# A change to a kernel

A Trainium2 kernel in Tile. Each change is traced through the code before it is run; then its result is given, and at the end why.

## The inputs

From the reference program:

~~~python
D_MODEL = 2048
BATCH = 1
SEQ = 256
DEPTH = 2
RMS_EPS = 1e-6
Q_BLOCK = 128
SSD_HEADS = 32
SSD_HEAD_DIM = 64
SSD_WIDTH = SSD_HEADS * SSD_HEAD_DIM
SSD_GROUPS = 4
SSD_STATE = 128
SSD_CONV = 4
SSD_CHUNK = 128
SSD_CONV_CH = SSD_WIDTH + 2 * SSD_GROUPS * SSD_STATE
MLA_HEADS = 16
MLA_Q_RANK = 512
MLA_KV_RANK = 512
MLA_NOPE = 128
MLA_ROPE = 64
MLA_V = 128
MLA_WIDTH = MLA_HEADS * MLA_V
ROPE_THETA = 10000.0
SB_HEADS = 16
SB_HEAD_DIM = 128
SB_WIDTH = SB_HEADS * SB_HEAD_DIM
FFN_HIDDEN = -(-(8 * D_MODEL) // (3 * 256)) * 256
IN_SPLITS = (SSD_WIDTH, SSD_CONV_CH, SSD_HEADS, MLA_Q_RANK, MLA_KV_RANK, MLA_ROPE)
IN_WIDTH = sum(IN_SPLITS)
IN_OFFSETS = tuple(int(v) for v in np.cumsum(IN_SPLITS)[:-1])
MIX_WIDTH = SSD_WIDTH + MLA_WIDTH
N_EVEN = (DEPTH + 1) // 2
N_ODD = DEPTH // 2
kernel_name = 'hybrid_ssd_mla_stickbreaking_block'
_drawn_inputs = setup_inputs
def setup_inputs(seed: int = 0) -> dict:
    key = jax.random.key(seed)
    ks = jax.random.split(key, 24)
    f32 = jnp.float32
    def dense(k, shape, fan_in):
        return jax.random.normal(k, shape, f32) * fan_in ** -0.5
    def gain(k, shape):
        return 1.0 + 0.02 * jax.random.normal(k, shape, f32)
    dt0 = jnp.exp(jax.random.uniform(ks[6], (N_EVEN, SSD_HEADS), f32, math.log(1e-3), math.log(1e-1)))
    return {
        'x': jax.random.normal(ks[0], (BATCH, SEQ, D_MODEL), f32),
        'mix_norm': gain(ks[1], (DEPTH, D_MODEL)),
        'ffn_norm': gain(ks[2], (DEPTH, D_MODEL)),
        'w_in': dense(ks[3], (N_EVEN, D_MODEL, IN_WIDTH), D_MODEL),
        'conv_w': dense(ks[4], (N_EVEN, SSD_CONV, SSD_CONV_CH), SSD_CONV),
        'conv_b': 0.02 * jax.random.normal(ks[5], (N_EVEN, SSD_CONV_CH), f32),
        'dt_bias': dt0 + jnp.log(-jnp.expm1(-dt0)),
        'a_log': jnp.log(jax.random.uniform(ks[7], (N_EVEN, SSD_HEADS), f32, 1.0, 16.0)),
        'd_skip': gain(ks[8], (N_EVEN, SSD_HEADS)),
        'ssd_norm': gain(ks[9], (N_EVEN, SSD_WIDTH)),
        'q_norm': gain(ks[10], (N_EVEN, MLA_Q_RANK)),
        'kv_norm': gain(ks[11], (N_EVEN, MLA_KV_RANK)),
        'w_uq': dense(ks[12], (N_EVEN, MLA_Q_RANK, MLA_HEADS * (MLA_NOPE + MLA_ROPE)), MLA_Q_RANK),
        'w_ukv': dense(ks[13], (N_EVEN, MLA_KV_RANK, MLA_HEADS * (MLA_NOPE + MLA_V)), MLA_KV_RANK),
        'w_out_even': dense(ks[14], (N_EVEN, MIX_WIDTH, D_MODEL), MIX_WIDTH),
        'w_qkv': dense(ks[15], (N_ODD, D_MODEL, 3 * SB_WIDTH), D_MODEL),
        'w_out_odd': dense(ks[16], (N_ODD, SB_WIDTH, D_MODEL), SB_WIDTH),
        'w_gate': dense(ks[17], (DEPTH, D_MODEL, FFN_HIDDEN), D_MODEL),
        'w_up': dense(ks[18], (DEPTH, D_MODEL, FFN_HIDDEN), D_MODEL),
        'w_down': dense(ks[19], (DEPTH, FFN_HIDDEN, D_MODEL), FFN_HIDDEN),
        'final_norm': gain(ks[20], (D_MODEL,)),
    }
def setup_inputs(seed=0):
    import zlib
    import numpy as np
    out = dict(_drawn_inputs(seed))
    spreads = {}
    factors = {'ffn_norm': 3.23,
     'conv_b': 2.815,
     'd_skip': 26.902,
     'ssd_norm': 17.462,
     'q_norm': 8.0,
     'kv_norm': 8.0,
     'final_norm': 8.228}
    for name, (base, spread) in spreads.items():
        noise = np.random.default_rng([zlib.crc32(name.encode()), seed]).standard_normal(out[name].shape)
        drawn = base * np.exp(spread * noise) if base else spread * noise
        out[name] = jnp.asarray(drawn.astype(out[name].dtype))
    for name, factor in factors.items():
        out[name] = (out[name] * factor).astype(out[name].dtype)
    return out
~~~

## The kernel

This version passes the check below. Parts that the changes do not touch are left out, as marked.

~~~python
from contextlib import ExitStack, contextmanager, nullcontext
import concourse.bass as bass
import concourse.tile as tile
from concourse import mybir
from concourse.masks import make_identity
from concourse._compat import with_exitstack
F32 = mybir.dt.float32
F32R = mybir.dt.float32r
BF16 = mybir.dt.bfloat16
AF = mybir.ActivationFunctionType
ALU = mybir.AluOpType
AX = mybir.AxisListType
P = 128
D = 2048
KD = D // P
S = 256
EPS = 1e-6
SSD_W = 2048
HID = 5632
# ... lines 20 to 41 stand in the diff
    def priority(self, at):
        keep, self.tc.cur_priority = self.tc.cur_priority, at
        yield
        self.tc.cur_priority = keep
    @contextmanager
    def urgent(self):
        traced = self.nc.cur_bb.bb.instructions
        keep, self.tc.cur_priority = self.tc.cur_priority, self.URGENT
        last = traced[-1]
        yield
        self.tc.cur_priority = keep
        n = next(k for k in reversed(range(len(traced))) if traced[k] is last) + 1
        self.pressing.extend((self.parts, ins) for ins in traced[n:]
                             if ins.engine in (mybir.EngineType.Activation, mybir.EngineType.DVE))
# ... lines 56 to 64 stand in the diff
        self.tasks.append(t)
        self.advance(t)
        return t
# ... lines 68 to 74 left out
    def join(self, t):
        while not t["done"]:
            self.advance(t)
    def tick(self):
        self.now += 1
        ready = [t for t in self.tasks if t["wake"] <= self.now]
# ... lines 81 to 111 stand in the diff
    def s2(self, shape, dt=F32):
        return self.ap.tile([P, *shape], dt, name=self.nm("s2"), tag="s2")
    def small(self, shape, tag, dt=F32, bufs=2):
        return self.sp.tile(shape, dt, name=self.nm(tag), tag=tag, bufs=bufs)
# ... lines 116 to 119 left out
    def tr(self, shape):
        return self.ptr.tile([P, *shape], F32, name=self.nm("tr"), tag="tr")
    def at(self, shape):
        return self.ptr.tile([P, *shape], F32, name=self.nm("at"), tag="tr")
# ... lines 124 to 130 stand in the diff
        for j in range(4):
            with self.priority(self.wprio + 1000 * j - 500):
                nc.sync.dma_start(self.xres[:, :, j * 512:(j + 1) * 512],
# ... lines 134 to 147 left out
    def small_loads(self, rows_a, rows_b):
# ... lines 149 to 155 left out
        for r, name in enumerate(("dt_bias", "a_log", "d_skip")):
            nc.gpsimd.dma_start(self.hp[:, r, :], i[name][0:1, :].partition_broadcast(P))
        self.rope = c([P, 2, 2, 32], "rope")
        nc.gpsimd.dma_start(self.rope, i["rope"].rearrange("(t p) c d -> p t c d", p=P))
    def constant_tiles(self, rows_m, rows_a, rows_b):
        nc = self.nc
        c = lambda shape, name, dt=F32: self.cp.tile(shape, dt, name=name)
        self.ident = c([P, P], "ident")
# ... lines 164 to 169 stand in the diff
        nc.gpsimd.memset(self.ones, 1.0)
        self.tri_u = c([P, P], "tri_u")
        nc.gpsimd.affine_select(self.tri_u, self.ones, [[1, P]], ALU.is_ge, 0.0, base=0, channel_multiplier=-1)
# ... lines 173 to 188 left out
    def vectors(self, rows, v):
        m = rows.shape[0]
        pt = self.tr([m])
        self.nc.tensor.transpose(pt, rows, self.ident[:m, :m])
        self.nc.vector.tensor_copy(v, pt)
    def rstd(self, ssq, n):
# ... lines 195 to 200 left out
    def newton(self, v, y, r):
# ... lines 202 to 209 left out
        nc.vector.tensor_scalar(r, r, -0.5, 1.5, op0=ALU.mult, op1=ALU.add)
        nc.vector.tensor_tensor(r, r, y, op=ALU.mult)
# ... lines 212 to 228 stand in the diff
                    self.split(hi, lo, pt)
            else:
                with self.urgent() if rank == self.URGENT else self.priority(rank or self.tc.cur_priority):
                    gk = [g[:, kk:kk + 1] for kk in (2 * k2, 2 * k2 + 1)]
                    for k in range(2):
                        act = self.nc.scalar.activation(hi[:, k], pt[:, k], AF.Copy, scale=gk[k])
                    for k in range(2):
                        dve = self.nc.vector.scalar_tensor_tensor(lo[:, k], pt[:, k], gk[k], hi[:, k].bitcast(F32),
# ... lines 237 to 242 stand in the diff
            yield wait if k2 == 0 else 1
            pt = self.tr([2, S])
            for k in range(2):
                for t in range(2):
                    self.nc.tensor.transpose(pt[:, k, t * P:(t + 1) * P], src(t, 2 * k2 + k), self.ident)
            o = self.s2([2, S])
            self.nc.vector.tensor_copy(o, pt)
            res.append(o)
    def evac(self, ps, func=AF.Copy, scale=None):
        res = []
        for t in range(2):
            o = self.s2([512])
            with self.urgent():
                if scale is None:
                    self.nc.scalar.copy(o, ps[t])
                else:
                    self.nc.scalar.activation(o, ps[t], func, scale=scale[:, t:t + 1])
            res.append(o)
        return res
    def load_split(self, view, nk, n):
        nc = self.nc
        for k0 in range(0, nk, 4):
            k1 = min(nk, k0 + 4)
# ... lines 266 to 285 stand in the diff
    def cols(wd, c0, n=512, r0=0, first=False):
        def view(w, k0, k1):
            step = 2 if first and k0 == 0 else k1 - k0
            for k in range(k0, k1, step):
                yield (w[:, k - k0:k - k0 + step, :n],
                       wd[r0 + k * P:r0 + (k + step) * P, c0:c0 + n].rearrange("(k p) n -> p k n", p=P))
        return view
# ... lines 293 to 302 stand in the diff
            ops = (*xT(k), *w)
            unit(k, 0, *ops)
            if k < nk - stagger:
                unit(k, 1, *ops)
            else:
                held.append((k, ops))
            self.tick()
        if done:
            done(0, ps[0])
        for k, ops in held:
            unit(k, 1, *ops)
        if done:
            done(1, ps[1])
        return ps
    def operand_tile(self, st, k, t):
        return tuple(o[:, t * P:(t + 1) * P] for o in self.pairs(st["xT"])(k))
    def pairs(self, blocks):
        def get(k):
            task, res = blocks[k // 4]
            self.join(task)
# ... lines 323 to 336 stand in the diff
            for t in range(2):
                self.square_sum(x[:, t, j * 512:(j + 1) * 512], st["ssq"][:, t, j:j + 1])
        self.operand_block(st, j, lambda t, k: x[:, t, j * 512 + k * P:j * 512 + (k + 1) * P],
                           g[:, 4 * j:4 * j + 4], squares, 9)
    def norm_begin(self):
        return {"ssq": self.small([P, 2, 4], "ssq"), **self.operand()}
    def norm_end(self, st, n=D):
        for task, _ in st["xT"]:
            self.join(task)
# ... lines 346 to 351 stand in the diff
            if scale is None:
                nc.vector.tensor_tensor(xs, c, xs, op=ALU.add)
            else:
                nc.vector.scalar_tensor_tensor(xs, c, scale[:, t:t + 1], xs, op0=ALU.mult, op1=ALU.add)
# ... lines 356 to 358 left out
    def project_residual(self, st, view, scale=None, done=None):
        nc, x = self.nc, self.xres
        def add(n):
            def take(t, c, s):
                nc.vector.tensor_tensor(s, c, s, op=ALU.add)
                self.add_tile(t, s, n, scale() if scale else None)
            return take
        for n in (0, 2):
            self.pair(st, view(n), view(n + 1), add(n), add(n + 1), self.HALF if n else self.LATE)
            if done:
                done(n)
# ... lines 370 to 376 stand in the diff
            res = []
            for t in range(2):
                yield 2 if t == 0 else 1
                pt = self.tr([4, P])
                for k in range(4):
                    nc.tensor.transpose(pt[:, k], src(t, k), self.ident)
                r = self.s2([4, P])
                with self.urgent():
                    nc.vector.tensor_tensor(r, pt, g.unsqueeze(2).to_broadcast([P, 4, P]),
                                            op=ALU.mult)
                res.append(r)
            if then:
                then()
            yield wait
            self.operand_ready(st, j, res, 1)
        st["xT"].append((self.spawn(gen()), None))
    def operand_ready(self, st, j, res, pace=0):
        nc = self.nc
        nc = self.nc
        st["A"][j] = res
        if len(st["A"]) < 2:
            return
        (a11, a21), (a12, a22) = st["A"][0], st["A"][1]
        sub = lambda o, p, q: nc.vector.tensor_tensor(o, p, q, op=ALU.subtract)
        def paced():
            if not pace:
                return nullcontext()
            return self.tc.issue_after(self.last_split)
        def gen():
            s1, s2, s4 = (self.s2([4, P]) for _ in range(3))
            with paced():
                nc.vector.tensor_tensor(s1, a21, a22, op=ALU.add)
                sub(s2, s1, a11)
            yield pace
            with paced():
                sub(a21, a11, a21)
                sub(s4, a12, s2)
            for n, a in enumerate((a11, a12, a22, s1, s2, a21, s4)):
                yield pace
                hi, lo = self.s2([4, P], F32R), self.s2([4, P], F32R)
                with paced():
                    self.split(hi, lo, a)
                st["S"].append((hi, lo))
        if pace:
            st["paced"] = self.spawn(gen())
        else:
            for _ in gen():
                pass
    def wload(self, view, k0):
# ... lines 426 to 447 stand in the diff
        raw = {}
        def load(*ms):
# ... lines 450 to 453 left out
        b11, b12, b22 = (raw[m] for m in ("b11", "b12", "b22"))
        src = {"M1": b11, "M3": b22, "M7": b12}
        t1, t2 = self.wsum(), self.wsum()
        src["M5"], src["M6"] = t1, t2
        self.join(st["xT"][0][0])
        self.join(st["xT"][1][0])
        if "paced" in st:
            self.join(st["paced"])
        z, p3, p2, p4 = self.banks
        self.banks = [p2, p4, z, p3]
        ps = {n: self.pacc.tile([P, 512], F32, name=self.nm("acc"), tag=b, bufs=1)
              for n, b in (("z", z), ("p3", p3), ("p2", p2), ("p4", p4))}
# ... lines 466 to 475 stand in the diff
                mm(b, lo, wh[:, k])
# ... lines 477 to 483 stand in the diff
                with self.urgent():
                    o = kept[keep] = self.s2([512])
                    self.kept = nc.scalar.copy(o, ps[b]).ins
            with self.urgent():
                for c, q, take, t in (("p2", "M1", left, 0), ("p4", "M7", left, 1), ("z", "M5", right, 1),
                                      ("p3", "M6", right, 0)):
                    if todo[c] == 0 and q in kept:
                        todo[c] = -1
# ... lines 492 to 498 stand in the diff
            if m == "M5":
                self.wsub(t2, b22, t1)
            if m == "M3":
                self.wsub(b12, b22, b12)
            if m == "M6":
                load("b21")
                b21 = src["M2"] = raw["b21"]
                src["M4"] = self.wsum()
                self.wsub(src["M4"], b21, t2)
# ... lines 508 to 514 stand in the diff
                for b in ("z", "p3") if int(m[1]) % 2 else ("p2", "p4"):
                    add(b, x[b in ("z", "p4")], w)
                continue
            add(bank[m], ops(m), w, m if m in ("M1", "M5", "M6", "M7") else None)
    def ffn(self, layer, st, gain_next):
        nc, i = self.nc, self.i
        wg, wu, wd = i["w_gate"][layer], i["w_up"][layer], i["w_down"][layer]
        rstd = None
        h = [None, None]
        def left(t, c, s):
            nonlocal rstd
            if rstd is None:
                rstd = self.norm_end(st)
            nc.vector.tensor_tensor(s, c, s, op=ALU.add)
            nc.scalar.activation(s, s, AF.Silu, scale=rstd[:, t:t + 1])
            h[t] = s
# ... lines 531 to 541 stand in the diff
        act, held = [], []
        for n in range(HID // 512):
            act.append(gate_up(n))
# ... lines 545 to 550 left out
        nst = self.norm_begin()
        for n in range(4):
            if gain_next is None:
                self.final(n, self.pairs(act), self.cols(wd, n * 512, r0=8 * 512), 12)
                continue
            down(act, 8, n)
            self.norm_block(nst, n, gain_next)
        return nst
    def final(self, n, aT, view, nk):
        nc, x = self.nc, self.xres
        if n == 0:
            self.xg = ([], [])
            self.fg = [self.s2([512]) for _ in range(4)]
# ... lines 564 to 570 left out
        def done(t, ps):
# ... lines 572 to 585 left out
            for j in range(4):
# ... lines 587 to 589 left out
                else:
                    nc.scalar.activation(xj, xj, AF.Copy, scale=r)
                (nc.sync if j < 2 else nc.scalar).dma_start(self.out[0, t * P:(t + 1) * P,
                                                                     j * 512:(j + 1) * 512], xj)
        self.project(aT, view, nk, done=done, stagger=8 if n == 3 else 0)
    def stick(self, st):
        nc, i = self.nc, self.i
        wq = i["w_qkv"][0]
        oT, xT, rstd = self.operand(), self.pairs(st["xT"]), None
        for g in range(4):
            qk = []
            for part in range(2):
                ps = self.project(xT, self.cols(wq, part * 2048 + g * 512), KD)
                rstd = rstd or self.norm_end(st)
                raw = self.evac(ps, AF.Copy, rstd)
                res = []
                qk.append((self.spawn(self.transpose_plain(
                    lambda t, k, raw=raw: raw[t][:, k * P:(k + 1) * P], res)), res))
            wts = []
            ws = self.spawn(self.stick_weights(qk, wts))
            ps = self.project(xT, self.cols(wq, 4096 + g * 512), KD)
            v = self.evac(ps, AF.Copy, rstd)
            res = []
            oT["xT"].append((self.spawn(self.stick_out(v, ws, wts, res, g, oT)), res))
        st = self.norm_begin()
        self.project_residual(oT, lambda n: self.cols(i["w_out_odd"][0], n * 512), None,
                              lambda n: self.norm_next(st, n, self.g_ffn[1]))
        return st
    def norm_next(self, st, n, g):
# ... lines 619 to 632 left out
    def stick_out(self, v, ws, wts, res, g, oT):
        nc = self.nc
        o = self.out_tiles(g)
        res.extend(o)
        for h in range(4):
            yield 8 if h == 0 else 2
            self.join(ws)
            w, hs = wts[h], slice(h * P, (h + 1) * P)
            po = self.at([S])
            nc.tensor.matmul(po, v[0][:, hs], w[:, P:3 * P], start=True, stop=False)
            nc.tensor.matmul(po[:, P:S], v[1][:, hs], w[:, 0:P], start=False, stop=True)
            self.out_head(g, o, h, po)
        if g < 2:
            self.operand_ready(oT, g, o, 1)
    def stick_weights(self, qk, res):
        nc = self.nc
        N = 3 * P
        yield 5
        for t, _ in qk:
            self.join(t)
        zs, es, parts = [], [], []
        for h in range(4):
            qT, kT = (r[h // 2][:, h % 2] for _, r in qk)
            pz = self.at([N])
            nc.tensor.matmul(pz[:, P:N], kT[:, 0:P], qT, start=True, stop=True)
            nc.tensor.matmul(pz[:, 0:P], kT[:, P:S], qT[:, P:S], start=True, stop=True)
            z, e = self.s2([N]), self.s2([N])
            nc.scalar.activation(z, pz, AF.Copy, scale=P ** -0.5)
            nc.gpsimd.affine_select(z[:, 0:S], z[:, 0:S], [[0, 2], [1, P]], ALU.is_gt, NEG, base=0,
                                    channel_multiplier=-1)
            nc.scalar.activation(e, z, AF.Abs)
            last = nc.scalar.activation(e, e, AF.Exp, scale=-1.0)
            zs.append(z)
            es.append(e)
            yield 1
        yield 2
        for z, e in zip(zs, es):
# ... lines 670 to 680 stand in the diff
            for m, e in enumerate((eh, el)):
                nc.tensor.matmul(pc[:, 2 * P:N], self.ones_r, e[:, 0:P], start=False, stop=m == 1)
            nc.vector.tensor_tensor(z, z, pc, op=ALU.subtract)
            nc.scalar.activation(z, z, AF.Exp)
            res.append(z)
            yield 2
    def even(self, st):
# ... lines 688 to 694 stand in the diff
            ps = self.project(xT, self.cols(win, OFF_XBC + n * 512, first=n == 4), KD)
            if n == 4:
                self.late_vectors()
                rstd = self.norm_end(st)
            raw = self.evac(ps, AF.Copy, rstd)
# ... lines 700 to 708 left out
        for off, g in ((OFF_CQ, self.g_q), (OFF_CKV, self.g_kv)):
            ps = self.project(xT, self.cols(win, off), KD)
            raw = self.evac(ps, AF.Copy, rstd)
# ... lines 712 to 718 left out
            cT.append((self.spawn(self.transpose_split(
                lambda t, k, raw=raw: raw[t][:, k * P:(k + 1) * P], res, g, 6)), res))
        ssq_u = self.small([P, 2, 4], "ssq")
        uT = self.operand()
        for n in range(4):
            ps = self.project(xT, self.cols(win, OFF_Z + n * 512), KD)
# ... lines 725 to 729 left out
            src, g = lambda t, k, n=n: y[n][t][:, k * P:(k + 1) * P], self.g_ssd[:, 4 * n:4 * n + 4]
            if n < 2:
                self.operand_block(uT, n, src, g)
# ... lines 733 to 742 stand in the diff
            self.mla_group(g, self.pairs(cT[:1]), self.pairs(cT[1:]), oT)
        st = self.norm_begin()
        self.project_residual(oT, lambda n: self.cols(wo, n * 512, r0=SSD_W), None,
                              lambda n: self.norm_next(st, n, self.g_ffn[0]))
        return st
    def dt_and_krope(self, rstd, xT):
# ... lines 749 to 751 left out
        for q in range(4):
            wh, wl = self.s2([4, 96], F32R), self.s2([4, 96], F32R)
            self.split(wh, wl, self.wdt[q])
            whl.append((wh, wl))
        pd = self.at([S])
        for k in range(KD):
            if k % 4 == 0:
                yield 8 if k == 0 else 1
            wh, wl = whl[k // 4][0][:, k % 4], whl[k // 4][1][:, k % 4]
            hi, lo = xT(k)
            nc.tensor.matmul(pd[:96], wh, hi, start=k == 0, stop=False)
            nc.tensor.matmul(pd[:96], wh, lo, start=False, stop=False)
            nc.tensor.matmul(pd[:96], wl, hi, start=False, stop=k == KD - 1)
        dkT = self.s2([S])[:96]
        nc.vector.tensor_copy(dkT, pd[:96])
        yield 2
        pt = self.tr([2, 96])
# ... lines 769 to 774 left out
        v, e, d, s2, q = (self.s2([2, 32]) for _ in range(5))
# ... lines 776 to 781 left out
        nc.vector.tensor_tensor(s2, e, e, op=ALU.mult)
# ... lines 783 to 806 left out
        pt = self.tr([P])
# ... lines 808 to 822 left out
    def apply_rope(self, dst, src, t, h):
# ... lines 824 to 835 left out
        tt(dst[:, :, 32:64], t1, t2, op=ALU.add)
    def conv(self, raw, n, res):
        nc = self.nc
        for k2 in range(2):
            yield (8 if n == 4 else 2) if k2 == 0 else 1
            pt = self.tr([2, S])
            for k in range(2):
                for t in range(2):
                    c = (2 * k2 + k) * P
                    nc.tensor.transpose(pt[:, k, t * P:(t + 1) * P], raw[t][:, c:c + P], self.ident)
            o = self.s2([2, S])
# ... lines 847 to 856 left out
    def cb(self, b, c):
# ... lines 858 to 873 left out
        pt = self.tr([4, P])
# ... lines 875 to 878 left out
    def ssd_group(self, g, conv, cconv, cb, xdt, y):
# ... lines 880 to 904 left out
        xT, cT = conv[1], cconv[1]
        yield 3
        for t in range(2):
            pt = self.tr([512])
# ... lines 909 to 918 left out
        st = self.s2([512])
# ... lines 920 to 933 left out
    def mla_group(self, g, cq, ckv, oT):
# ... lines 935 to 939 left out
            def view(w, k0, k1):
                for k in range(k0, k1):
                    yield (w[:, k - k0, :4 * n].rearrange("p (h c) -> p h c", c=n),
                           wd[:, k, h0:h0 + 4, c0:c0 + n])
# ... lines 944 to 951 left out
        o, left = self.out_tiles(g), [0, 1, 2, 3]
# ... lines 953 to 957 left out
        tasks = [self.spawn(self.mla_head(h, qp, q, k, v, g, o, 2 + 4 * h, done), self.URGENT) for h in range(4)]
        oT["xT"].append((self.spawn(self.wait_all(tasks)), o))
    def wait_all(self, tasks):
# ... lines 961 to 965 left out
        rp, res = self.s2([2, 4, 64]), []
# ... lines 967 to 981 left out
    def mla_head(self, h, qp, q, k, v, g, o, wait, done):
        nc = self.nc
        scale = 192 ** -0.5
        yield wait
        for t, _ in (qp, q, k):
# ... lines 987 to 990 left out
        for q0, q1, c0, ks in ((0, P, 0, P), (P, S, P, S)):
# ... lines 992 to 1008 left out
        pt = self.tr([3 * P])
# ... lines 1010 to 1023 left out
        st = self.norm_begin()
# ... lines 1025 to 1027 left out
        st = self.even(st)
        st = self.ffn(0, st, self.g_mix[1])
        st = self.stick(st)
# ... lines 1031 to 1040 left out
    half = 32
# ... lines 1042 to 1049 left out
    arrays, args = {}, {}
# ... lines 1051 to 1053 left out
        args[name] = nc.dram_tensor(f"in_{name}_dram", a.shape, mybir.dt.from_np(a.dtype), kind="ExternalInput").ap()
# ... lines 1055 to 1059 left out
~~~

## The check

Each version is built for the chip and then run in the instruction-level simulator with its race detector on. The run must end, and the outputs must be finite and agree with the reference within bounds. A version can fail by a data race, a semaphore race, a deadlock, NaN or inf, wrong values, a read of memory that it has not written, or a refusal by the build. The simulator fills memory that was never written with NaN and refuses most reads of bytes that still belong to an earlier tile. Tile gives a tile its slot at its first write; tiles of one tag take their slots in the order in which the code first writes them, while other ready work may be reordered; a deadlock over slots is found when the kernel is built.

## Change 1, to the kernel above

~~~diff
--- before.py
+++ after.py
@@ -20,22 +20,30 @@
 HT = HID // P
 OFF_Z, OFF_XBC, OFF_DT, OFF_CQ, OFF_CKV, OFF_KR = 0, 2048, 5120, 5152, 5664, 6176
 NEG = -1.0e30
+class Slot:
+    def __init__(self, raw, part):
+        self.raw, self.part, self.last, self.readers = raw, part, None, []
+        self.left = self.time = 0
+    def used(self, product, time):
+        self.last, self.time = product.ins, time
+        self.left -= 1
 class Trunk:
     def __init__(self, ctx, tc, ins, out):
         self.tc, self.nc, self.i, self.out = tc, tc.nc, ins, out
         ec = ctx.enter_context
         self.cp = ec(tc.tile_pool(name="const", bufs=1))
         self.sp = ec(tc.tile_pool(name="small", bufs=2))
+        self.dp = ec(tc.tile_pool(name="scratch", bufs=1, space=bass.MemoryType.DRAM))
         self.weight_slots()
         self.ap = ec(tc.tile_pool(name="acts", bufs=42))
         ps = bass.MemoryType.PSUM
         self.pacc = ec(tc.tile_pool(name="pacc", bufs=1, space=ps))
         self.ptr = ec(tc.tile_pool(name="ptr", bufs=4, space=ps))
-        self.dp = ec(tc.tile_pool(name="scratch", bufs=1, space=bass.MemoryType.DRAM))
         self.banks = ["acc0", "acc1", "acc2", "acc3"]
         self.n = self.parts = 0
+        self.cast = None
         self.pressing = []
-        self.now, self.tasks = 0, []
+        self.now, self.clock, self.tasks = 0, 0, []
         self.wprio = 100000
         tc.cur_priority = 10000000
     @contextmanager
@@ -56,9 +64,9 @@
     def after_urgent(self):
         order = ExitStack()
         for part, ins in self.pressing:
-            if part <= self.parts - 3:
+            if part <= self.parts - len(self.slots["wh"]):
                 order.enter_context(self.tc.issue_after(ins))
-        self.pressing = [p for p in self.pressing if p[0] > self.parts - 3]
+        self.pressing = [p for p in self.pressing if p[0] > self.parts - len(self.slots["wh"])]
         return order
     def spawn(self, gen, rank=None):
         t = {"gen": gen, "wake": self.now, "done": False, "rank": rank or self.tc.cur_priority}
@@ -81,31 +89,42 @@
         for t in ready[:2]:
             if not t["done"]:
                 self.advance(t)
-    HIGH, LOW, SUMS = 3, 6, 2
+    HIGH, LOW, SUMS = 4, 6, 2
     def weight_slots(self):
         nc, n = self.nc, self.HIGH + self.LOW + self.SUMS
         base = -(-nc.sbuf_base // 1024) * 1024
-        nc.alloc_sbuf_tensor("arena", [P, n * 2048], F32, align_bytes=1024)
+        nc.alloc_sbuf_tensor("arena", [P, n * 2048 + 4096], F32, align_bytes=1024)
         self.slots = {"wh": [], "w": [], "wsum": []}
         for k in range(n):
             tag = "wh" if k < self.HIGH else "w" if k < self.HIGH + self.LOW else "wsum"
             at = lambda name, shape, dt, o=0: nc.alloc_sbuf_tensor_at(name, shape, dt, offset=base + 8192 * k + o)
-            part = at(f"{tag}part{k}", [P, 4, 512], F32R)
-            raw = None if tag == "wh" else at(f"{tag}raw{k}", [P, 4, 512], F32)
-            self.slots[tag].append((raw, part))
-            if tag == "wsum":
-                self.extra = getattr(self, "extra", [])
-                self.extra += [at(f"s2x{k}{q}", [P, 512], F32, 2048 * q) for q in range(4)]
-    def s2x(self, shape, dt=F32):
-        return self.extra.pop(0).ap()
+            part = at(f"{tag}{k}", [P, 4, 512], F32R).ap()
+            raw = None if tag == "wh" else at(f"{tag}{k}", [P, 4, 512], F32).ap()
+            self.slots[tag].append(Slot(raw, part))
+        at = lambda name, shape, q=0: nc.alloc_sbuf_tensor_at(
+            name, shape, F32, offset=base + 8192 * n + 2048 * q).ap()
+        self.more_high = [self.slots["wh"].pop()]
+        self.xres = at("xres", [P, 2, D])
+        self.spare = [at(f"spare{q}", [P, 512], q) for q in range(8)]
     def wsum(self):
         return self.wtile("wsum")
     def wtile(self, tag="w"):
-        slot = self.slots[tag].pop(0)
-        self.slots[tag].append(slot)
-        return [x.ap() if x is not None else None for x in slot]
+        slot = min((s for s in self.slots[tag] if s.left == 0), key=lambda s: s.time)
+        slot.readers, slot.left = [], -1
+        return slot
+    def filled(self, slot, *writers):
+        if slot.last is not None:
+            for ins in writers:
+                self.tc.add_manual_dep(ins, slot.last.name, mybir.DependencyInfo(
+                    mybir.DependencyClass.Sync, mybir.DependencyReason.DATA), reason="the low part's last product")
+    def overwrite(self, slot, ins):
+        for r in slot.readers:
+            self.tc.add_manual_dep(ins, r.name, mybir.DependencyInfo(
+                mybir.DependencyClass.NoSync, mybir.DependencyReason.DATA), reason="the tile's sums")
     def high(self):
-        return self.wtile("wh")[1]
+        slot = self.slots["wh"].pop(0)
+        self.slots["wh"].append(slot)
+        return slot.part
     def nm(self, s):
         self.n += 1
         return f"{s}_{self.n}"
@@ -124,7 +143,6 @@
     def constants(self):
         nc, i = self.nc, self.i
         c = lambda shape, name, dt=F32: self.cp.tile(shape, dt, name=name)
-        self.xres = c([P, 2, D], "xres")
         rows_m, rows_a, rows_b = self.s2([P])[:32], self.s2([P])[:56], self.s2([P])[:120]
         with self.priority(0):
             nc.sync.dma_start(rows_m, i["mix_norm"].rearrange("l (k p) -> (l k) p", p=P))
@@ -164,6 +182,8 @@
         make_identity(nc, self.ident)
         warm = self.small([P, 1], "warm")
         nc.scalar.activation(warm, self.ident[:, 0:1], AF.Exp)
+        self.ident_r = c([P, P], "ident_r", F32R)
+        nc.gpsimd.dma_start(self.ident_r.bitcast(F32), self.ident)
         self.identb = c([P, P], "identb", BF16)
         make_identity(nc, self.identb)
         self.ones = c([P, P], "ones")
@@ -212,17 +232,27 @@
     def square_sum(self, src, col):
         junk = self.s2([512])
         self.nc.scalar.activation(junk[:, :src.shape[-1]], src, AF.Square, accum_out=col)
-    def split(self, hi, lo, src):
-        nc = self.nc
-        nc.scalar.copy(hi, src)
+    def split(self, hi, lo, src, weight=False):
+        nc = self.nc
+        cast = nc.scalar.copy(hi, src).ins
+        if weight:
+            if self.cast is not None:
+                self.tc.add_manual_dep(cast, self.cast.name, mybir.DependencyInfo(
+                    mybir.DependencyClass.NoSync, mybir.DependencyReason.DATA), reason="weight tiles in order")
+            self.cast = cast
         return nc.vector.tensor_tensor(lo, src, hi.bitcast(F32), op=ALU.subtract).ins
-    def transpose_split(self, src, res, g=None, wait=3, rank=None):
+    def transpose(self, out, src):
+        if src.dtype == F32R:
+            self.nc.tensor.transpose(out.bitcast(F32R), src, self.ident_r)
+        else:
+            self.nc.tensor.transpose(out, src, self.ident)
+    def transpose_split(self, src, res, g=None, wait=3, rank=None, raw=None):
         for k2 in range(2):
             yield wait if k2 == 0 else 1
             pt = self.tr([2, S])
             for k in range(2):
                 for t in range(2):
-                    self.nc.tensor.transpose(pt[:, k, t * P:(t + 1) * P], src(t, 2 * k2 + k), self.ident)
+                    self.transpose(pt[:, k, t * P:(t + 1) * P], src(t, 2 * k2 + k))
             hi, lo = self.s2([2, S], F32R), self.s2([2, S], F32R)
             if g is None:
                 with self.urgent() if rank == self.URGENT else self.priority(rank or self.tc.cur_priority):
@@ -237,6 +267,10 @@
                                                                   op0=ALU.mult, op1=ALU.subtract)
                 if rank and rank >= 99000 and k2 == 0:
                     self.first = [act.ins, dve.ins]
+            if raw is not None:
+                r = self.s2([2, S])
+                self.nc.vector.tensor_tensor(r, hi.bitcast(F32), lo.bitcast(F32), op=ALU.add)
+                raw.append(r)
             res.append((hi, lo))
     def transpose_plain(self, src, res, wait=4):
         for k2 in range(2):
@@ -266,20 +300,20 @@
             res = []
             with self.priority(self.wprio):
                 self.wprio += 1000
-                w, wl = self.wtile()
-                for dst, src in view(w, k0, k1):
-                    nc.sync.dma_start(dst, src)
+                slot = self.wtile()
+                w, wl = slot.raw, slot.part
+                self.filled(slot, *[nc.sync.dma_start(dst, src).ins for dst, src in view(w, k0, k1)])
                 self.parts += 1
                 order = self.after_urgent()
                 for ins in self.first if self.wprio <= 105000 else ():
                     order.enter_context(self.tc.issue_after(ins))
-                wh = self.high()
+                wh, slot.left = self.high(), 2 * (k1 - k0)
                 step = 1 if self.wprio < 102000 else 2 if self.wprio < 106000 else k1 - k0
                 for c in range(0, k1 - k0, step):
                     d = c + step
-                    self.last_split = self.split(wh[:, c:d, :n], wl[:, c:d, :n], w[:, c:d, :n])
+                    self.last_split = self.split(wh[:, c:d, :n], wl[:, c:d, :n], w[:, c:d, :n], True)
                 for k in range(k0, k1):
-                    res.append((wh[:, k - k0, :n], wl[:, k - k0, :n]))
+                    res.append((wh[:, k - k0, :n], wl[:, k - k0, :n], slot))
                 order.close()
             yield from res
     @staticmethod
@@ -293,10 +327,11 @@
     def project(self, xT, view, nk, n=512, done=None, stagger=0):
         nc = self.nc
         ps = [self.acc([n]) for _ in range(2)]
-        def unit(k, t, hi, lo, wh, wl):
+        def unit(k, t, hi, lo, wh, wl, slot):
             ts = slice(t * P, (t + 1) * P)
             nc.tensor.matmul(ps[t], hi[:, ts], wh, start=k == 0, stop=False)
-            nc.tensor.matmul(ps[t], hi[:, ts], wl, start=False, stop=False)
+            self.clock += 1
+            slot.used(nc.tensor.matmul(ps[t], hi[:, ts], wl, start=False, stop=False), self.clock)
             nc.tensor.matmul(ps[t], lo[:, ts], wh, start=False, stop=k == nk - 1)
         held = []
         for k, w in enumerate(self.load_split(view, nk, n)):
@@ -323,14 +358,39 @@
             hi, lo = res[k % 4 // 2]
             return hi[:, k % 2], lo[:, k % 2]
         return get
-    def norm_block(self, st, j, g, wait=2, rank=None):
+    def norm_block(self, st, j, g, wait=2, rank=None, blocks=False, spill=None, pause=2):
         x, res = self.xres, []
+        raw = st["raw"].setdefault(j, []) if blocks and j < 2 else None
         def gen():
             yield from self.transpose_split(
-                lambda t, k: x[:, t, j * 512 + k * P:j * 512 + (k + 1) * P], res, g[:, 4 * j:4 * j + 4], wait, rank)
+                lambda t, k: x[:, t, j * 512 + k * P:j * 512 + (k + 1) * P], res, g[:, 4 * j:4 * j + 4], wait, rank,
+                raw)
             for t in range(2):
                 self.square_sum(x[:, t, j * 512:(j + 1) * 512], st["ssq"][:, t, j:j + 1])
+            if spill is not None:
+                self.nc.gpsimd.dma_start(spill[j], x[:, :, j * 512:(j + 1) * 512])
+            if blocks and j == 1:
+                yield pause
+                yield from self.operand_sums(st)
         st["xT"].append((self.spawn(gen()), res))
+    def operand_sums(self, st):
+        sub = lambda o, p, q: self.nc.vector.tensor_tensor(o, p, q, op=ALU.subtract)
+        add = lambda o, p, q: self.nc.vector.tensor_tensor(o, p, q, op=ALU.add)
+        s1, s2, s3, s4 = ([self.s2([4, P])] * 2 for _ in range(4))
+        at = lambda s, k: s[0][:, 2 * k:2 * k + 2]
+        steps = []
+        for k in range(2):
+            a = {(t, j): st["raw"][j][k][:, :, t * P:(t + 1) * P] for t in range(2) for j in range(2)}
+            steps += [(add, at(s1, k), a[1, 0], a[1, 1]), (sub, at(s2, k), at(s1, k), a[0, 0]),
+                      (sub, at(s3, k), a[0, 0], a[1, 0]), (sub, at(s4, k), a[0, 1], at(s2, k))]
+        for f, *args in steps:
+            f(*args)
+        for n, a in ((5, s1), (6, s2), (7, s3), (3, s4)):
+            yield 1
+            hi, lo = self.s2([4, P], F32R), self.s2([4, P], F32R)
+            self.split(hi, lo, a[0])
+            st["S"].append((hi, lo))
+        st["raw"] = None
     def norm_operand(self, st, j, g):
         x = self.xres
         def squares():
@@ -346,6 +406,10 @@
         s = self.small([P, 2], "ssqs")
         self.nc.vector.tensor_reduce(s, st["ssq"], AX.X, ALU.add)
         return self.rstd(s, n)
+    def load_residual(self, src):
+        for j in range(4):
+            self.nc.gpsimd.dma_start(self.xres[:, :, j * 512:(j + 1) * 512],
+                                     src(j).rearrange("(t p) d -> p t d", p=P))
     def add_tile(self, t, c, j, scale=None):
         nc, xs = self.nc, self.xres[:, t, j * 512:(j + 1) * 512]
         with self.urgent():
@@ -370,7 +434,7 @@
                 done(n + 1)
     URGENT = 50000
     def operand(self):
-        return {"xT": [], "A": {}, "S": []}
+        return {"xT": [], "A": {}, "S": [], "raw": {}}
     def operand_block(self, st, j, src, g, then=None, wait=1):
         nc = self.nc
         def gen():
@@ -426,22 +490,26 @@
         w = self.wtile()
         with self.priority(self.wprio):
             self.wprio += 100
-            for dst, src in view(w[0], k0, k0 + 4):
-                self.nc.sync.dma_start(dst, src)
+            self.filled(w, *[self.nc.sync.dma_start(dst, src).ins for dst, src in view(w.raw, k0, k0 + 4)])
         return w
-    def wsplit(self, w):
-        wh, (raw, wl) = self.high(), w
+    def wsplit(self, w, uses):
+        wh, wl = self.high(), w.part
         self.parts += 1
         with self.priority(self.wprio), self.after_urgent():
             self.wprio += 100
-            self.last_split = self.split(wh, wl, raw)
-        return wh, wl
+            self.last_split = self.split(wh, wl, w.raw, True)
+        self.overwrite(w, self.last_split)
+        w.left = uses
+        return wh, wl, w
     def wsub(self, o, p, q):
         with self.priority(self.wprio):
             self.wprio += 100
-            (o, _), (p, _), (q, _) = o, p, q
-            self.nc.vector.tensor_tensor(o, p, q, op=ALU.subtract)
-    HALF = ("M1", "M5", "c0", "M3", "M6", "M2", "M7", "M4", "c1", "c2", "c3")
+            ins = self.nc.vector.tensor_tensor(o.raw, p.raw, q.raw, op=ALU.subtract).ins
+        for w in (p, q):
+            w.readers.append(ins)
+        if not o.readers:
+            self.filled(o, ins)
+    HALF = ("M1", "M5", "c0", "M3", "M6", "M2", "M4", "M7", "c2", "c1", "c3")
     LATE = ("M1", "M5", "M3", "M6", "M2", "M7", "M4", "c0", "c1", "c2", "c3")
     def pair(self, st, va, vb, left, right, order=HALF):
         nc = self.nc
@@ -466,10 +534,11 @@
         todo = {"z": 5, "p3": 4, "p2": 3, "p4": 3}
         started, kept = set(), {}
         def mm(b, x, y, stop=False):
-            nc.tensor.matmul(ps[b], x, y, start=b not in started, stop=stop, skip_group_check=True)
+            m = nc.tensor.matmul(ps[b], x, y, start=b not in started, stop=stop, skip_group_check=True)
             started.add(b)
+            return m
         def add(b, x, w, keep=None):
-            wh, wl = w
+            wh, wl, slot = w
             n = len(x)
             for k, (hi, lo) in enumerate(x):
                 mm(b, hi, wh[:, k])
@@ -477,7 +546,8 @@
                 if k == 1 and n > 2:
                     self.tick()
             for k, (hi, lo) in enumerate(x):
-                mm(b, hi, wl[:, k], stop=k == n - 1)
+                self.clock += 1
+                slot.used(mm(b, hi, wl[:, k], stop=k == n - 1), self.clock)
             self.tick()
             todo[b] -= 1
             if keep:
@@ -492,7 +562,12 @@
                         take(t, ps[c], kept[q])
         bank = {"M1": "z", "M6": "z", "M7": "z", "M5": "p3", "M3": "p3", "M2": "p2", "M4": "p4"}
         place = {"M1": 0, "M2": 1, "M4": 2, "M5": 3, "M6": 4, "M7": 5, "M3": 6}
-        ops = lambda m: [(st["S"][place[m]][0][:, k], st["S"][place[m]][1][:, k]) for k in range(4)]
+        if st["raw"] is None:
+            place.update(M5=0, M6=1, M7=2, M3=3)
+        def ops(m):
+            if st["raw"] is None and m in ("M1", "M2", "M4"):
+                return [self.operand_tile(st, k + 4 * (m != "M1"), m == "M4") for k in range(4)]
+            return [tuple(o[:, k] for o in st["S"][place[m]]) for k in range(4)]
         for m in order:
             if m == "M1":
                 self.wsub(t1, b12, b11)
@@ -508,7 +583,7 @@
             if m[0] == "c":
                 load(m)
                 src[m] = raw[m]
-            w = self.wsplit(src[m])
+            w = self.wsplit(src[m], 8 if m[0] == "c" else 4)
             if m[0] == "c":
                 k0 = 8 + int(m[1]) // 2 * 4
                 x = [[self.operand_tile(st, k0 + k, t) for k in range(4)] for t in range(2)]
@@ -531,11 +606,14 @@
         def right(t, c, s):
             nc.vector.tensor_tensor(s, c, s, op=ALU.add)
             nc.vector.scalar_tensor_tensor(h[t], s, rstd[:, t:t + 1], h[t], op0=ALU.mult, op1=ALU.mult)
+            words = self.s2([512], F32R)
+            nc.gpsimd.dma_start(words.bitcast(F32), h[t])
+            h[t] = words
         def gate_up(n):
             self.pair(st, self.cols(wg, n * 512), self.cols(wu, n * 512), left, right)
             res = []
             return self.spawn(self.transpose_split(
-                lambda t, k, h=tuple(h): h[t][:, k * P:(k + 1) * P], res, rank=self.URGENT)), res
+                lambda t, k, h=tuple(h): h[t][:, k * P:(k + 1) * P], res, wait=6, rank=self.URGENT)), res
         def down(act, n0, n):
             ps = self.project(self.pairs(act), self.cols(wd, n * 512, r0=n0 * 512), 4 * len(act))
             self.add_residual(ps, n)
@@ -670,11 +748,17 @@
             with self.tc.issue_after(last.ins):
                 nc.scalar.activation(e, e, AF.Ln, bias=1.0)
             nc.vector.scalar_tensor_tensor(e, z, 0.0, e, op0=ALU.max, op1=ALU.add)
+        def parted(e):
             eh, el = self.s2([N], F32R), self.s2([N], F32R)
             self.split(eh, el, e)
-            parts.append((eh, el))
-        yield 5
-        for z, (eh, el) in zip(zs, parts):
+            return eh, el
+        yield 3
+        parts.append(parted(es[0]))
+        yield 2
+        for h, z in enumerate(zs):
+            eh, el = parts[h]
+            if h < 3:
+                parts.append(parted(es[h + 1]))
             pc = self.at([N])
             for m, e in enumerate((eh, el)):
                 nc.tensor.matmul(pc, self.tri_l, e, start=m == 0, stop=False)
@@ -688,7 +772,7 @@
         nc, i = self.nc, self.i
         win = i["w_in"][0]
         xT = self.pairs(st["xT"])
-        xdt = [[self.s2x([512]) for _ in range(2)] for _ in range(4)]
+        xdt = [[self.spare[2 * n + t] for t in range(2)] for n in range(4)]
         y = [[self.s2([512]) for _ in range(2)] for _ in range(4)]
         conv, ssd = {}, []
         for n in (4, 5, 0, 1, 2, 3):
@@ -733,10 +817,12 @@
             else:
                 res = []
                 uT["xT"].append((self.spawn(self.transpose_split(src, res, g, 6)), res))
+        self.load_residual(lambda j: i["x"][0, :, j * 512:(j + 1) * 512])
         su = self.small([P, 2], "ssqs")
         nc.vector.tensor_reduce(su, ssq_u, AX.X, ALU.add)
         r_u = self.rstd(su, SSD_W)
         wo = i["w_out_even"][0]
+        self.slots["wh"] += self.more_high
         self.project_residual(uT, lambda n: self.cols(wo, n * 512), lambda: r_u)
         oT = self.operand()
         for g in range(4):
~~~

### Trace

1. Hunks in order.
 - `Slot` class; DRAM pool `dp` opened earlier; `clock`, `cast` fields.
 - `after_urgent`: constant 3 becomes `len(self.slots["wh"])`.
 - `weight_slots`: HIGH 3 to 4, arena grown, `xres` and eight `spare` tensors over the same 16384 bytes, raw and part under one name, one high tile parked in `more_high`.
 - `wtile`, `filled`, `overwrite`, `high`: slot choice by `left` and `time`, with manual edges.
 - `xres` leaves the const pool; `ident_r` added.
 - `split`: NoSync chain between weight casts; `transpose` helper.
 - `load_split`, `project`: triples and counters.
 - `norm_block`, `operand_sums`, `raw`: optional path.
 - `wload`, `wsplit`, `wsub`, `HALF`, `mm`, `add`, `ops`.
 - `ffn`: `words` tiles in F32R, wait 3 to 6.
 - `stick_weights`: splits staggered.
 - `even`: `xdt` in `spare`, `load_residual`, fourth high tile.

2. Arena geometry. n = 4+6+2 = 12, so slots occupy 98304 bytes per partition. The allocation is (12*2048+4096)*4 = 114688 bytes. `xres` is 2*2048*4 = 16384 bytes at offset 98304 and ends at 114688. `spare7` starts at 98304+14336 and ends at 114688. All views are inside.

3. Does space run out? The old arena of 90112 plus `xres` of 16384 made 106496; growth is 8192, plus 512 for `ident_r`. The acts pool is 42*2048 = 86016, giving 200704 with the arena, against about 212992 usable by the Trainium skill's SBUF page. About 12 KiB remains for const and small. The visible const tiles are 256 to 512 bytes each; the others are left out, so the total cannot be formed. A small risk stays.

4. Is the in-place low part ordered? `nc.scalar.copy(hi, src)` reads raw, then `tensor_tensor(lo, src, hi.bitcast(F32))` needs hi, so the write over raw follows the cast. The matmul on `wl` reads what that write left. The next DMA into the slot gets `filled`, a Sync edge to `slot.last`. `wtile` takes a slot only at `left` 0, so `slot.last` is then its last traced product. In the earlier code DMAs refilled raw under the same bytes as a distinct part tensor with no manual edge at all, while matmuls still read the part. Under tracking by name alone, six rotating slots with prefetch would have raced. Overlap by address is therefore seen there, where raw and part had different names; here they share one name, and the manual edges carry the order.

5. Can `min(...)` find no free slot? In `load_split`, `left` becomes 2*(k1-k0) = 8; four k with two units each bring it to 0 before the generator asks for the next tile. With `stagger=8` of 12, the last two tiles stay held at 4 left; six exist. In `pair`, b11, b12 and b22 are taken at -1. M1's `wsplit` sets 4 and its four low products bring 0. c tiles get 8: two banks times four. Three are held at most, and at M6 only b12 and b21. The body of `load` is left out, but nothing printed exceeds six.

6. wsum slots: t1 and t2 are both taken. At M6 `self.wsum()` needs one free: M5 split t1 and made its four products, so t1's slot has `left` 0. `t2 = b22 - t1` is traced before M5's split. M4's difference goes to t1's old slot, `readers` is empty, so `filled` adds the edge to M5's last product. M6 then splits t2 after M4's difference read it. Readers and overwriter are both on VectorE, a strict FIFO. The skill does not let a FIFO stand in for a read-after-write; this is write-after-read with the same walk order, kept by the NoSync edge of `overwrite`, and whether the detector accepts it without a wait stays a doubt.

7. `wsub(b12, b22, b12)`: readers are appended before the test, so `filled` is skipped; b12 was filled by its own DMA. Correct.

8. New `HALF`: "M1 M5 c0 M3 M6 M2 M4 M7 c2 c1 c3". Bank z takes M1, M6, M7, c1, c3, five as `todo` says. The copies kept are M1; M1+M6; M1+M6+M7. M7 precedes c1 and c3, so no c product enters a kept copy. p3 keeps M5 before M3 and c1. c0 and c2 go to p2 and p4, which finish at c2, after M7's copy exists. Left tiles come at c2 and right tiles at c3, so `h[t]` is set before `right`. Sums unchanged.

9. Cast chain. Each edge points to an earlier traced weight cast on ScalarE. `after_urgent` edges also point back, to instructions at least three (later four) parts old. The high tile being rewritten is exactly that old. All edges point backward in trace order, so no cycle appears.

10. `more_high`: slot 3 is popped, unused, then appended before the first residual projection. Rotation then has four. Nothing else maps its bytes.

11. `spare` over `xres`. The first norm reads `xres` in transposes and squares; `norm_end` joins these tasks at n == 4, before the `ssd_group` tasks that can produce `xdt`. Then `load_residual` rewrites all four 512-column blocks from `x`, in the layout [p, t, d] used by the reads. Is `xdt` still to be read when that DMA is traced? The z loop needs `y[n]` from group n for all four n, so the groups' reads of `xdt` are likely traced before the DMA; its join lines are left out. No printed line updates `xres` before, so the reload restores the right value. Ordering between differently named overlays rests on address tracking, as in step 4; the old `s2x` views over the wsum slots needed the same.

12. F32R words. `nc.gpsimd.dma_start(words.bitcast(F32), h[t])` copies equal dtypes, all 512 columns. `ident_r` is filled the same way from `ident`. The transpose has F32R input, identity and a `bitcast(F32R)` output in PSUM, a 4-byte dtype. The PSUM page says transposes write the input dtype uncast, so no rounding is expected. Whether the builder accepts DMA-fed F32R is not settled by it; bitcasting is already the form for `hi`.

13. Do `words` raise the acts peak? At the first `right`, four kept tiles live. The s tile's last access precedes the DMA, so its slot can free for `words`; then h[t] frees after the DMA. Peak stays four. Afterwards two words replace two h tiles. With wait 6, where another pair follows directly, the transpose wakes in c0 (two ticks each for M1 and M5, then c0's), when two copies are kept; M6's is not yet taken. The growth is at most one kept copy, M5's. The `held` lines are left out, so the total is not formed.

14. `stick_weights`: `parts` gets es[0] first, then es[h+1] during h < 3, so `parts[h]` exists for h = 0..3. Each `es` is complete before. Fewer tiles live at once.

15. `blocks` and `spill` default off; `raw` stays `{}`, never None, so `ops` uses the old `S` places. Triples are unpacked in every printed consumer.

16. Weighing: no printed line gives a certain fault. The riskiest access is `load_residual` over the `spare` bytes, closed by address overlap tracking and the reload from `x`. Next come the acts slot count in ffn, the SBUF total, and one name for two allocations. The forecast is a pass.

Verdict before the run: it passes the check (chance of passing: 69 in 100).

### Result

The version passed the check. It also gave the right result on a Trainium2 chip.

## Why change 1 passed

A near version read memory that it had not written, or went out of bounds:

~~~text
RuntimeError: Attempt to read data for sbuf tensor ident_r_88 (id: 30) accessed memory that's potentially conflicting with
  - ident_87 (line 108, id: 29)
~~~

From that version to this one (the hunks that bear on the fault; 15 others are left out):

~~~diff
--- before.py
+++ after.py
@@ -104,9 +104,6 @@
         at = lambda name, shape, q=0: nc.alloc_sbuf_tensor_at(
             name, shape, F32, offset=base + 8192 * n + 2048 * q).ap()
+        self.more_high = [self.slots["wh"].pop()]
         self.xres = at("xres", [P, 2, D])
-        self.xres_r = nc.alloc_sbuf_tensor_at("xres_r", [P, 2, D], F32R, offset=base + 8192 * n).ap()
-        self.ident = nc.alloc_sbuf_tensor_at("ident", [P, P], F32, offset=base + 8192 * (n + 2)).ap()
-        self.ident_r = nc.alloc_sbuf_tensor_at("ident_r", [P, P], F32R, offset=base + 8192 * (n + 2)).ap()
-        self.saved = [self.dp.tile([P, 2, 512], F32, name=f"saved{j}") for j in range(4)]
         self.spare = [at(f"spare{q}", [P, 512], q) for q in range(8)]
     def wsum(self):
@@ -187,7 +179,10 @@
         nc = self.nc
         c = lambda shape, name, dt=F32: self.cp.tile(shape, dt, name=name)
+        self.ident = c([P, P], "ident")
         make_identity(nc, self.ident)
         warm = self.small([P, 1], "warm")
         nc.scalar.activation(warm, self.ident[:, 0:1], AF.Exp)
+        self.ident_r = c([P, P], "ident_r", F32R)
+        nc.gpsimd.dma_start(self.ident_r.bitcast(F32), self.ident)
         self.identb = c([P, P], "identb", BF16)
         make_identity(nc, self.identb)
@@ -247,4 +242,9 @@
             self.cast = cast
         return nc.vector.tensor_tensor(lo, src, hi.bitcast(F32), op=ALU.subtract).ins
+    def transpose(self, out, src):
+        if src.dtype == F32R:
+            self.nc.tensor.transpose(out.bitcast(F32R), src, self.ident_r)
+        else:
+            self.nc.tensor.transpose(out, src, self.ident)
     def transpose_split(self, src, res, g=None, wait=3, rank=None, raw=None):
         for k2 in range(2):
@@ -364,5 +364,5 @@
         def gen():
             yield from self.transpose_split(
-                lambda t, k: self.xres_r[:, t, j * 512 + k * P:j * 512 + (k + 1) * P], res, g[:, 4 * j:4 * j + 4], wait, rank,
+                lambda t, k: x[:, t, j * 512 + k * P:j * 512 + (k + 1) * P], res, g[:, 4 * j:4 * j + 4], wait, rank,
                 raw)
             for t in range(2):
@@ -397,5 +397,5 @@
             for t in range(2):
                 self.square_sum(x[:, t, j * 512:(j + 1) * 512], st["ssq"][:, t, j:j + 1])
-        self.operand_block(st, j, lambda t, k: self.xres_r[:, t, j * 512 + k * P:j * 512 + (k + 1) * P],
+        self.operand_block(st, j, lambda t, k: x[:, t, j * 512 + k * P:j * 512 + (k + 1) * P],
                            g[:, 4 * j:4 * j + 4], squares, 9)
     def norm_begin(self):
@@ -409,5 +409,6 @@
     def load_residual(self, src):
         for j in range(4):
-            self.nc.gpsimd.dma_start(self.xres[:, :, j * 512:(j + 1) * 512], src(j))
+            self.nc.gpsimd.dma_start(self.xres[:, :, j * 512:(j + 1) * 512],
+                                     src(j).rearrange("(t p) d -> p t d", p=P))
     def add_tile(self, t, c, j, scale=None):
         nc, xs = self.nc, self.xres[:, t, j * 512:(j + 1) * 512]
@@ -608,9 +607,12 @@
             nc.vector.tensor_tensor(s, c, s, op=ALU.add)
             nc.vector.scalar_tensor_tensor(h[t], s, rstd[:, t:t + 1], h[t], op0=ALU.mult, op1=ALU.mult)
+            words = self.s2([512], F32R)
+            nc.gpsimd.dma_start(words.bitcast(F32), h[t])
+            h[t] = words
         def gate_up(n):
             self.pair(st, self.cols(wg, n * 512), self.cols(wu, n * 512), left, right)
             res = []
             return self.spawn(self.transpose_split(
-                lambda t, k, h=tuple(h): h[t][:, k * P:(k + 1) * P], res, rank=self.URGENT)), res
+                lambda t, k, h=tuple(h): h[t][:, k * P:(k + 1) * P], res, wait=6, rank=self.URGENT)), res
         def down(act, n0, n):
             ps = self.project(self.pairs(act), self.cols(wd, n * 512, r0=n0 * 512), 4 * len(act))
~~~

The easiest place to break was the F32R transposes. `transpose` reads `self.ident_r`, so its bytes must be written under that name.

In this version `self.ident_r = c([P, P], "ident_r", F32R)` is its own tile, and `nc.gpsimd.dma_start(self.ident_r.bitcast(F32), self.ident)` fills it. The activations are treated likewise: `words = self.s2([512], F32R)` is filled by a DMA from `h[t]`.

The near version placed `ident` and `ident_r` at one offset, `base + 8192 * (n + 2)`, and likewise `xres_r` over `xres`. No printed line writes `ident_r` under its own name. The message names exactly that pair: reading `ident_r_88` conflicts with `ident_87`. The rule, from the message and the check, is that most reads must not find bytes that another tensor's write still owns. An equal address is not enough.

The remaining overlays meet the rule because they are written before they are read. `split` writes `slot.part` in the subtraction that is itself the last read of those bytes as `raw`, and the products read `part` after it; `load_residual` rewrites all four blocks of `xres` over `spare`.

The trace in hindsight. The forecast was right. Step 12 held the deciding lines, the DMA into `ident_r` and `words`, but asked only about dtype and never about bytes owned by another name. Step 11 applied the right test to `xres` over `spare`.

Step 16 rated that overlay the riskiest and closed it partly by "address overlap tracking". That, like step 4's "Overlap by address is therefore seen", is an inference from the earlier code passing.

Recounting the 114688 and 200704 bytes, the 8 and 4 uses, and bank z's five products confirms them. 

The result settles the doubts about SBUF space, the acts slots, F32R filled by DMA and one name for two allocations. Steps 3, 5, 11 and 13 leaned partly on left-out lines.

To carry over. When a change reads data through a second allocation at the same offset, check that the last write to the bytes before each read goes through that name. Without such a write, most reads through the second of two allocations at one offset do not pass this check's read rule.
